# A change to a kernel

A Trainium2 kernel in raw Bass. Each change is traced through the code before it is run; then its result is given, and at the end why.

## The inputs

From the reference program:

~~~python
D_MODEL = 1024
BATCH = 1
SEQ = 256
DEPTH = 2
N_A_LAYERS = DEPTH // 2
N_B_LAYERS = DEPTH - N_A_LAYERS
N_DENSE = (DEPTH + 1) // 2
N_MOE = DEPTH // 2
D_RNN = D_MODEL
N_LRU_BLOCKS = 8
LRU_BW = D_RNN // N_LRU_BLOCKS
CONV_W = 4
LRU_C = 8.0
N_HEADS = 16
HEAD_DIM = 64
D_ATTN = N_HEADS * HEAD_DIM
Q_BLOCK = 128
D_FF = 2816
N_EXPERTS = 8
TOP_K = 2
D_EXP = 3584
EPS = 1e-6
kernel_name = "yoco_rglru_fox_moe_hybrid"
_drawn_inputs = setup_inputs
def setup_inputs(seed: int = 0) -> dict:
    key = jax.random.key(seed)
    ks = jax.random.split(key, 24)
    f32 = jnp.float32
    def nrm(k, shape, fan_in):
        return jax.random.normal(k, shape, f32) * (fan_in ** -0.5)
    x = jax.random.normal(ks[0], (BATCH, SEQ, D_MODEL), f32)
    norm_g = 1.0 + 0.02 * jax.random.normal(ks[1], (DEPTH, 2, D_MODEL), f32)
    lru_w_in = nrm(ks[2], (N_A_LAYERS, D_MODEL, 2 * D_RNN), D_MODEL)
    lru_conv_w = nrm(ks[3], (N_A_LAYERS, CONV_W, D_RNN), CONV_W)
    lru_conv_b = 0.02 * jax.random.normal(ks[4], (N_A_LAYERS, D_RNN), f32)
    lru_gate_w = nrm(ks[5], (N_A_LAYERS, 2, N_LRU_BLOCKS, LRU_BW, LRU_BW), LRU_BW)
    lru_gate_b = 0.1 * jax.random.normal(ks[6], (N_A_LAYERS, 2, D_RNN), f32)
    u = jax.random.uniform(ks[7], (N_A_LAYERS, D_RNN), f32, minval=0.9, maxval=0.999)
    s = u ** (1.0 / LRU_C)
    lru_lambda = jnp.log(s) - jnp.log1p(-s)
    lru_w_out = nrm(ks[8], (N_A_LAYERS, D_RNN, D_MODEL), D_RNN)
    kv_norm_g = 1.0 + 0.02 * jax.random.normal(ks[9], (D_MODEL,), f32)
    w_kvf = nrm(ks[10], (D_MODEL, 2 * D_ATTN + N_HEADS), D_MODEL)
    b_f = 3.0 + 0.5 * jax.random.normal(ks[11], (N_HEADS,), f32)
    fox_w_qg = nrm(ks[12], (N_B_LAYERS, D_MODEL, 2 * D_ATTN), D_MODEL)
    fox_w_o = nrm(ks[13], (N_B_LAYERS, D_ATTN, D_MODEL), D_ATTN)
    mlp_w_gu = nrm(ks[14], (N_DENSE, D_MODEL, 2 * D_FF), D_MODEL)
    mlp_w_down = nrm(ks[15], (N_DENSE, D_FF, D_MODEL), D_FF)
    moe_router = nrm(ks[16], (N_MOE, D_MODEL, N_EXPERTS), D_MODEL)
    moe_w_gu = nrm(ks[17], (N_MOE, N_EXPERTS, D_MODEL, 2 * D_EXP), D_MODEL)
    moe_w_down = nrm(ks[18], (N_MOE, N_EXPERTS, D_EXP, D_MODEL), D_EXP)
    final_norm_g = 1.0 + 0.02 * jax.random.normal(ks[19], (D_MODEL,), f32)
    return {"x": x, "norm_g": norm_g, "lru_w_in": lru_w_in, "lru_conv_w": lru_conv_w,
            "lru_conv_b": lru_conv_b, "lru_gate_w": lru_gate_w, "lru_gate_b": lru_gate_b,
            "lru_lambda": lru_lambda, "lru_w_out": lru_w_out, "kv_norm_g": kv_norm_g,
            "w_kvf": w_kvf, "b_f": b_f, "fox_w_qg": fox_w_qg, "fox_w_o": fox_w_o,
            "mlp_w_gu": mlp_w_gu, "mlp_w_down": mlp_w_down, "moe_router": moe_router,
            "moe_w_gu": moe_w_gu, "moe_w_down": moe_w_down, "final_norm_g": final_norm_g}
def setup_inputs(seed=0):
    import zlib
    import numpy as np
    out = dict(_drawn_inputs(seed))
    spreads = {}
    factors = {'kv_norm_g': 3.728, 'final_norm_g': 2.83}
    for name, (base, spread) in spreads.items():
        noise = np.random.default_rng([zlib.crc32(name.encode()), seed]).standard_normal(out[name].shape)
        drawn = base * np.exp(spread * noise) if base else spread * noise
        out[name] = __import__('jax').numpy.asarray(drawn.astype(out[name].dtype))
    for name, factor in factors.items():
        out[name] = (out[name] * factor).astype(out[name].dtype)
    return out
~~~

## The kernel

This version passes the check below. Parts that the changes do not touch are left out, as marked.

~~~python
from contextlib import ExitStack
import concourse.bass as bass
from concourse import mybir
P = 128
D = 1024
T = 256
NT = T // P
KD = D // P
NHEADS = 16
HD = D // NHEADS
D_FF = 2816
D_EXP = 3584
NE = 8
# ... lines 14 to 17 left out
UW = 2048
RAW = 6
SPL = 3
LEAD = SPL - 1
HALF = D // 2
PS = 3
U_XB, U_GB, U_OUT = 0, 4, 8
PAIRS = D_FF // (2 * P)
U_FF = 12
# ... lines 27 to 37 stand in the diff
    f32, f32r, bf16, i32 = mybir.dt.float32, mybir.dt.float32r, mybir.dt.bfloat16, mybir.dt.int32
    ALU, ACT, AX = mybir.AluOpType, mybir.ActivationFunctionType, mybir.AxisListType
    ctx = ExitStack()
    with ctx:
        def sb(name, shape, dt=f32, into=ctx):
            return into.enter_context(nc.sbuf_tensor(name, shape, dt))
        def sem(name):
            return ctx.enter_context(nc.semaphore(name))
        raw = sb("raw", [P, RAW, UW])
        w_hi = sb("w_hi", [P, SPL, UW], f32r)
        w_lo = sb("w_lo", [P, SPL, UW], f32r)
        act_hi = sb("act_hi", [P, KD, T], f32r)
        act_lo = sb("act_lo", [P, KD, T], f32r)
# ... lines 51 to 53 left out
        xs = sb("xs", [P, NT, D])
        ident = sb("ident", [P, P])
        ident_bf = sb("ident_bf", [P, P], bf16)
        ones = sb("ones", [P, T])
        upto = sb("upto", [P, P])
        before = sb("before", [P, P])
        maskf = sb("maskf", [P, P])
        mask_bf = sb("mask_bf", [P, P], bf16)
        iota = sb("iota", [P, P])
# ... lines 63 to 75 left out
        neghalf = sb("neghalf", [P, NT])
        lam_s = sb("lam_s", [P, 8, KD])
        m4ls = sb("m4ls", [P, KD])
        negmax = sb("negmax", [P, PS, NT])
        psums = sb("psums", [P, PS, NT])
        pinv = sb("pinv", [P, PS, NT])
        route = sb("route", [P, 12, NT, NE])
# ... lines 83 to 93 stand in the diff
            rc = sb("rc", [P, KD, T], f32, lru)
            gelu = sb("gelu", [P, KD, T], f32, lru)
            gate_w = sb("gate_w", [P, 2 * KD, P], f32, lru)
            i_sb = sb("i_sb", [P, 2, 2, T], f32, lru)
        th = xs[:, :, :].rearrange("p t d -> p (t d)").rearrange("p (c n) -> p c n", c=KD)
# ... lines 99 to 106 left out
            prob = sb("prob", [P, PS, 3 * P], f32, att)
            prob_T = sb("prob_T", [P, 2, 3 * P], f32, att)
        tg = th
# ... lines 110 to 124 stand in the diff
        smallw_loaded, gfin_loaded, stored = (sem(n) for n in ("smallw_loaded", "gfin_loaded", "stored"))
        blank, consts, consts_v = sem("blank"), sem("consts"), sem("consts_v")
        rows_T, cols_ready = sem("rows_T"), sem("cols_ready")
        small_hi, small_lo = sem("small_hi"), sem("small_lo")
        lam_abs, lam_exp = sem("lam_abs"), sem("lam_exp")
        sq_act, sq_dve, msq_ready, rstd_ready, xs_ready = (sem(n) for n in ("sq_act", "sq_dve", "msq_ready", "rstd_ready", "xs_ready"))
        norm_T, act_hi_done, act_lo_done = sem("norm_T"), sem("act_hi_done"), sem("act_lo_done")
        link_v = sem("link_v")
        pad_ready, xb_ready, tap0_ready, xc_ready, gates_done = (sem(n) for n in ("pad_ready", "xb_ready", "tap0_ready", "xc_ready", "gates_done"))
        sig_done, loga_ready, decay_done, bx_done, sqrt_done, gelu_done = (sem(n) for n in ("sig_done", "loga_ready", "decay_done", "bx_done", "sqrt_done", "gelu_done"))
        yl_ready, alt_hi_done, alt_lo_done, x_added = (sem(n) for n in ("yl_ready", "alt_hi_done", "alt_lo_done", "x_added"))
        silu_done, h_done, hid_hi_done, hid_lo_done = (sem(n) for n in ("silu_done", "h_done", "hid_hi_done", "hid_lo_done"))
        f_done, f_abs, f_exp, c_blank, c_ready, c_hi_done, c_lo_done, c_sel_ready = (sem(n) for n in ("f_done", "f_abs", "f_exp", "c_blank", "c_ready", "c_hi_done", "c_lo_done", "c_sel_ready"))
        k_ready, v_ready, q_ready, tg_ready = (sem(n) for n in ("k_ready", "v_ready", "q_ready", "tg_ready"))
        s_done, s_ready, p_exp, p_norm, pt_done, pt_ready, pv_done, o_ready = (sem(n) for n in ("s_done", "s_ready", "p_exp", "p_norm", "pt_done", "pt_ready", "pv_done", "o_ready"))
# ... lines 140 to 146 stand in the diff
            return w.rearrange("(k p) n -> p k n", p=P)[:, :, bass.ds(c * 256, 256)]
        def square(w, col_half, k_half):
            return w.rearrange("(k p) n -> p k n", p=P)[:, 4 * k_half:4 * k_half + 4, HALF * col_half:HALF * col_half + HALF]
# ... lines 150 to 152 left out
        e_gu = moe_w_gu[0].rearrange("e (k p) n -> e p k n", p=P)
        e_dn = moe_w_down[0].rearrange("e (k p) n -> e p k n", p=P)
# ... lines 155 to 160 left out
        def _(sp):
            def load(u, n, width, src):
                if not (isinstance(n, int) and u + RAW * n < RAW):
                    sp.wait_ge(lo_done, units(u, n) - RAW + 1)
                dst = raw[:, u % RAW, :].rearrange("p (k n) -> p k n", n=width)
# ... lines 166 to 190 left out
            for c in range(4):
                load(U_V + c, 0, HALF, square(w_kvf[:, D:2 * D], c // 2, c % 2))
            for c in range(8):
                load(U_Q + c, 0, 256, cols256(w_qg, c))
# ... lines 195 to 209 stand in the diff
                    load(U_MOE + k, J6 * j, width, src)
            with sp.Fori(0, NE) as j:
                expert(j, j, 0, JU)
            expert(NE, 0, 0, LEAD)
            sp.wait_ge(njobs_ready, 1)
            jobs = sp.value_load(njobs[0:1, 0:1], min_val=NE, max_val=2 * NE)
# ... lines 216 to 226 left out
        def _(pool):
# ... lines 228 to 242 left out
            g.affine_select(out=maskf[:], in_=maskf[:], compare_op=ALU.is_ge, fill=NEG, base=0,
                            pattern=[[-1, P]], channel_multiplier=1).then_inc(consts, 1)
            def norm_scale(n):
                pool.wait_ge(sq_act, n + 1)
                pool.wait_ge(sq_dve, n + 1)
# ... lines 248 to 265 stand in the diff
            a = nc.scalar
            def split_hi(u, n=0):
                act.wait_ge(raw_full[u % RAW], raw_count(u, n))
                if not (isinstance(n, int) and u + RAW * n < SPL):
                    act.wait_ge(unit_used, units(u, n) - SPL + 1)
                a.activation(w_hi[:, u % SPL, :], raw[:, u % RAW, :], ACT.Copy).then_inc(hi_done, 1)
            def squares(n):
                a.activation(xs[:, 0, :], x[:, 0, :], ACT.Square, accum_out=ss[:, n, 0:1]).then_inc(sq_act, 1)
            def norm_hi(m, gain, hi, lo_before=None):
                for c in range(KD):
# ... lines 276 to 280 left out
                    a.activation(hi[:, c, :], bank[c // 2][:, (c % 2) * T:(c % 2 + 1) * T], ACT.Copy,
                                 scale=cols[:, gain + c:gain + c + 1]).then_inc(act_hi_done, 1)
# ... lines 283 to 303 left out
            def decays(h):
                part = slice(4 * h, 4 * h + 4)
# ... lines 306 to 311 left out
            for k in range(U_FF):
# ... lines 313 to 338 left out
                if k in (7, 8):
                    for c in (2 * k - 14, 2 * k - 13):
                        act.wait_ge(yl_ready, c + 1)
                        a.activation(alt_hi[:, 2 * c:2 * c + 2, :], gelu[:, 2 * c:2 * c + 2, :], ACT.Copy).then_inc(alt_hi_done, 1)
# ... lines 343 to 346 left out
            norm_hi(1, R_NORM + KD, act_hi)
            split_hi(U_FF + LEAD)
            def ff_silu(u_gate, n, p, m):
# ... lines 350 to 359 stand in the diff
            split_hi(U_FF + 2 + LEAD)
            with act.Fori(0, (PAIRS - 1) // 2) as i:
                for m in (1, 2):
# ... lines 363 to 366 left out
                    act.wait_ge(unit_used, units(u, i))
# ... lines 368 to 377 left out
            for k in range(1, 13):
# ... lines 379 to 387 left out
                if k in (6, 8):
                    half = (k - 6) // 2
# ... lines 390 to 428 left out
            a.activation(alt_hi[:].rearrange("p c n -> p (c n)"), xs[:].rearrange("p t d -> p (t d)"), ACT.Copy).then_inc(xs_hi_done, 1)
            norm_hi(3, R_NORM + 3 * KD, act_hi)
            act.wait_ge(v1_ready, 1)
            for t in range(NT):
                a.activation(route[:, 5, t, :], route[:, 0, t, :], ACT.Exp, bias=rcol[:, 0, t:t + 1]).then_inc(e_ready, 1)
            def tokens_hi(j):
                for c in range(KD):
                    if c % 4 == 0:
# ... lines 437 to 471 stand in the diff
            v = nc.vector
            chain = [0]
            def link(ins):
                chain[0] += 1
                ins.then_inc(link_v, 1)
                dve.wait_ge(link_v, chain[0])
            def split_lo(u, n=0):
                dve.wait_ge(hi_done, units(u, n) + 1)
                v.tensor_tensor(w_lo[:, u % SPL, :], raw[:, u % RAW, :], w_hi[:, u % SPL, :].bitcast(f32),
                                ALU.subtract).then_inc(lo_done, 1)
            def squares(n):
                v.tensor_tensor_reduce(out=xs[:, 1, :], in0=x[:, 1, :], in1=x[:, 1, :], scale=1.0, scalar=0.0,
                                       op0=ALU.mult, op1=ALU.add, accum_out=ss[:, n, 1:2]).then_inc(sq_dve, 1)
# ... lines 485 to 506 left out
            def log_sigmoid(s, z_min, out_scale, out):
                link(v.scalar_tensor_tensor(out=s(5), in0=s(5), scalar=1.0, in1=s(3), op0=ALU.add, op1=ALU.mult))
                link(v.scalar_tensor_tensor(out=s(5), in0=s(5), scalar=-2.0, in1=z_min, op0=ALU.mult, op1=ALU.add))
                link(v.tensor_scalar(out, s(5), out_scale, None, ALU.mult))
            def add_to_x(count_sem, banks, halves=(0, 1)):
                for t in range(NT):
                    for half in halves:
                        part = x[:, t, HALF * half:HALF * half + HALF]
                        v.tensor_tensor(part, part, banks(t, half), ALU.add).then_inc(count_sem, 1)
# ... lines 516 to 521 stand in the diff
            for row in (0, 32, 64, 96):
                v.tensor_copy(head_1[row:row + NHEADS, :], ident[row:row + NHEADS, row:row + NHEADS]).then_inc(consts_v, 1)
            dve.wait_ge(rows_T, 1)
            link(v.tensor_copy(cols[:], bank[7][:, 0:R_END]))
            lam = cols[:, R_LAM:R_LAM + KD]
            v.scalar_tensor_tensor(out=lam_s[:, 0, :], in0=lam, scalar=-1.0, in1=lam, op0=ALU.mult,
# ... lines 528 to 539 left out
            def gated(c):
                part = slice(2 * c, 2 * c + 2)
                dve.wait_ge(gelu_done, c + 1)
                v.tensor_tensor(gelu[:, part, :], gelu[:, part, :], rc[:, part, :], ALU.mult).then_inc(yl_ready, 1)
            def gated_lo(c):
                part = slice(2 * c, 2 * c + 2)
                dve.wait_ge(alt_hi_done, c + 1)
                v.tensor_tensor(alt_lo[:, part, :], gelu[:, part, :], alt_hi[:, part, :].bitcast(f32), ALU.subtract).then_inc(alt_lo_done, 1)
            for k in range(U_FF):
# ... lines 549 to 563 left out
                if k in (4, 5):
                    h = k - 4
                    part = slice(4 * h, 4 * h + 4)
# ... lines 567 to 569 left out
                if k in (5, 6):
                    h = k - 5
                    part = slice(4 * h, 4 * h + 4)
# ... lines 573 to 602 left out
            dve.wait_ge(unit_used, U_OUT + 4)
# ... lines 604 to 607 left out
            norm_lo(1, R_NORM + KD, act_hi, act_lo)
            split_lo(U_FF + LEAD)
            split_lo(U_FF + 1 + LEAD)
            def ff_hid(u_up, n, p, m):
                dve.wait_ge(silu_done, p + 1)
# ... lines 613 to 621 stand in the diff
                for m in (1, 2):
                    u = U_FF + 3 * m - 1
                    split_lo(u + 1 + LEAD, i)
# ... lines 625 to 627 left out
            dve.wait_ge(unit_used, U_K)
# ... lines 629 to 669 left out
            for i in range(NHEADS + 6):
# ... lines 671 to 691 left out
                if i >= 7 and i % 2 == 1:
                    hp = (i - 7) // 2
                    dve.wait_ge(alt_hi_done, 4 + hp + 1)
                    v.scalar_tensor_tensor(out=alt_lo[:, hp, :], in0=q_T[:, hp, :], scalar=0.5, in1=alt_hi[:, hp, :].bitcast(f32),
                                           op0=ALU.mult, op1=ALU.subtract).then_inc(alt_lo_done, 1)
            for k in range(4):
                if k == 2:
                    dve.wait_ge(unit_used, U_O + 2)
                    add_to_x(x_added, lambda t, half: bank[2 * half + t][:], (0,))
                split_lo(U_O + k + LEAD)
            dve.wait_ge(unit_used, U_O + 4)
            add_to_x(x_added, lambda t, half: bank[2 * half + t][:], (1,))
            dve.wait_ge(x_added, 12)
# ... lines 705 to 711 stand in the diff
            dve.wait_ge(logits_done, 1)
            v.tensor_copy(logit_T[:], bank[4][0:NE, 0:T]).then_inc(logitT_ready, 1)
            dve.wait_ge(logits_done, 2)
            link(v.tensor_copy(both(LOG), bank[5][:, 0:NT * NE].rearrange("p (t e) -> p t e", t=NT)))
            for t in range(NT):
                last = v.max(top8[:, t, :], route[:, LOG, t, :])
            link(last)
            v.tensor_scalar(rcol[:, 0, :], top8[:, :, 0], -1.0, None, ALU.mult).then_inc(v1_ready, 1)
# ... lines 720 to 724 left out
            link(v.tensor_scalar(rcol[:, 2, :], rcol[:, 1, :], -1.0, 2.0, ALU.mult, ALU.add))
            for t in range(NT):
                last = v.scalar_tensor_tensor(out=route[:, INC, t, :], in0=route[:, INC, t, :], scalar=rcol[:, 2, t:t + 1],
                                              in1=route[:, EQ, t, :], op0=ALU.is_le, op1=ALU.mult)
            link(last)
# ... lines 730 to 756 stand in the diff
                        dve.wait_ge(tok_hi_done, KD * j + c + 4)
                    part = (slice(None), c // 2, slice((c % 2) * P, (c % 2 + 1) * P))
# ... lines 759 to 813 stand in the diff
            for t in range(NT):
                v.scalar_tensor_tensor(out=xs[:, t, :], in0=x[:, t, :], scalar=rstd[:, 4, t:t + 1], in1=gfin_bc[:],
                                       op0=ALU.mult, op1=ALU.mult).then_inc(out_ready, 1)
        @block.tensor
        def _(pe):
            t_ = nc.tensor
            def mm3(dst, l_hi, l_lo, r_hi, r_lo, start, stop):
                t_.matmul(dst, l_lo, r_hi, start=start, stop=False)
                t_.matmul(dst, l_hi, r_lo, start=False, stop=False)
                return t_.matmul(dst, l_hi, r_hi, start=False, stop=stop)
# ... lines 824 to 835 left out
            def moving_unit(u, a_hi, a_lo, k_half, dst, before_k=None):
                unit_ready(u)
                for k in range(4):
                    kk = 4 * k_half + k
# ... lines 840 to 849 left out
            def transpose_x(n):
                for t in range(NT):
                    pe.wait_ge(xs_ready, 2 * n + t + 1)
                    for c in range(KD):
                        dst = bank[c // 2][:, (c % 2) * T + t * P:(c % 2) * T + (t + 1) * P]
# ... lines 855 to 940 left out
            for i in range(NHEADS + 3):
                if i < NHEADS:
# ... lines 943 to 949 left out
                    for t in range(NT):
                        keys, queries = slice(0, P * (t + 1)), slice(P * t, P * (t + 1))
                        dst = bank[i % 2][:, P * t:P * t + P * (t + 1)]
# ... lines 953 to 1001 left out
            t_.matmul(bank[5][:, 2 * NE:3 * NE], ones[:, 0:P], m1, start=False, stop=True).then_inc(rank_done, 1)
            src_hi = alt_hi[:].rearrange("p c n -> p (c n)")
            src_lo = alt_lo[:].rearrange("p c n -> p (c n)")
            def gather():
                for c in range(KD):
                    dst = bank[6 + c // 4][:, (c % 4) * P:(c % 4 + 1) * P]
                    for t in range(NT):
                        w = slice(t * D + c * P, t * D + (c + 1) * P)
                        t_.matmul(dst, src_lo[:, w], sel[:, t, :], start=(t == 0), stop=False)
# ... lines 1011 to 1047 stand in the diff
            gather()
            keep_warm(7, 3)
            pe.wait_ge(njobs_ready, 1)
# ... lines 1051 to 1091 stand in the diff
def kernel(**inputs):
    import numpy as _np
    import concourse.bacc as _bacc
    from concourse.bass_utils import run_bass_kernel_spmd as _run
# ... lines 1096 to 1105 left out
~~~

## The check

Each version is built for the chip and then run in the instruction-level simulator with its race detector on. The run must end, and the outputs must be finite and agree with the reference within bounds. A version can fail by a data race, a semaphore race, a deadlock, NaN or inf, wrong values, a read of memory that it has not written, or a refusal by the build. The simulator fills memory that was never written with NaN and refuses most reads of bytes that still belong to an earlier tile. The race detector takes semaphore waits and drains, with what follows from them, as order. Queue order serves between TensorE's matmuls and transposes, except in the row-tile case below; on another engine it does not order a compute instruction's write after an earlier compute instruction's read, whatever the distance. It also counts as data races, when nothing orders them, two engines on one PSUM bank and 32-partition quadrant, reads included; two matmuls from different row tiles of one tiling mode into one bank and quadrant; and two Pool instructions in which different Q7 cores both read or both write the same 16 partitions, the cores being counted from each operand's start partition. A wait on an engine's compute instruction covers its earlier compute instructions. Most reads of SBUF or PSUM bytes last written under another tensor's name are refused, padding included.

## Change 1, to the kernel above

~~~diff
--- before.py
+++ after.py
@@ -27,11 +27,17 @@
 U_K = U_FF + 3 * PAIRS
 U_V, U_Q, U_G, U_O = U_K + 4, U_K + 8, U_K + 12, U_K + 16
 U_MOE = U_O + 4
-CH = D_EXP // 512
-JU = 6 * CH
+JU = 42
 J6 = JU // RAW
+NPAIR = 4
+WIDE = 1024
+G_AT, U_AT, D_AT = (0, 8, 20, 32), (4, 12, 24, 34), (16, 28, 36, 40)
+GU_UNITS, D_UNITS = (4, 4, 4, 2), (4, 4, 4, 2)
+T_AFTER = (11, 23, 33, 39)
+TOK_AFTER = 37
+ROWS = 17 * P
+PAD = 8
 R_NORM, R_KVN, R_CB, R_CW, R_GB, R_LAM, R_END = 0, 32, 40, 48, 80, 96, 104
-SLOT_COLS = 2 * NE + 1
 def yoco_kernel(nc, x_in, norm_g, lru_w_in, lru_conv_w, lru_conv_b, lru_gate_w, lru_gate_b, lru_lambda,
                 lru_w_out, kv_norm_g, w_kvf, b_f, fox_w_qg, fox_w_o, mlp_w_gu, mlp_w_down,
                 moe_router, moe_w_gu, moe_w_down, final_norm_g, out):
@@ -83,11 +89,17 @@
         top8 = sb("top8", [P, NT, 8])
         rcol = sb("rcol", [P, 4, NT])
         logit_T = sb("logit_T", [NE, T])
-        slot_of = sb("slot_of", [P, NT, SLOT_COLS])
-        gate_of = sb("gate_of", [P, NT, SLOT_COLS])
+        slot0 = sb("slot0", [P, NT])
+        pick = sb("pick", [P, 2, NT, NE])
+        row_f = sb("row_f", [P, 4, 2, NT])
+        row_i = sb("row_i", [P, 2, NT], i32)
+        prod = sb("prod", [P, 2, NT, NE])
+        gate_t = sb("gate_t", [P, 2, NT])
+        first_row = sb("first_row", [P, NT, NE])
+        zeros = sb("zeros", [P, D])
         njobs_f = sb("njobs_f", [P, 2])
         njobs = sb("njobs", [P, 1], i32)
-        gslot = sb("gslot", [P, 1])
+        sb("pad_to_64_bytes", [P, PAD])
         with ExitStack() as lru:
             xb_pad = sb("xb_pad", [P, KD, T + CONV_W - 1], f32, lru)
             xc = sb("xc", [P, KD, T], f32, lru)
@@ -110,15 +122,18 @@
         with ExitStack() as ffn:
             hid_hi = sb("hid_hi", [P, 2, 512], f32r, ffn)
             hid_lo = sb("hid_lo", [P, 2, 512], f32r, ffn)
-            silu = sb("silu", [P, 512], f32, ffn)
-            hid = sb("hid", [P, 512], f32, ffn)
-            y_hi = sb("y_hi", [P, D], f32r, ffn)
-            y_lo = sb("y_lo", [P, D], f32r, ffn)
+            silu = sb("silu", [P, WIDE], f32, ffn)
+            hid = sb("hid", [P, WIDE], f32, ffn)
+            tok = sb("tok", [P, D], f32, ffn)
+            y_sb = sb("y_sb", [P, D], f32, ffn)
             sel = sb("sel", [P, NT, P], f32r, ffn)
-            sel_g = sb("sel_g", [P, NT, P], f32, ffn)
-            sel_T = sb("sel_T", [P, T], f32r, ffn)
             gfin_bc = sb("gfin_bc", [P, D], f32, ffn)
-        bank = [ctx.enter_context(nc.psum_tensor(f"bank{i}", [P, 512], f32)) for i in range(8)]
+            gmoe_bc = sb("gmoe_bc", [P, D], f32, ffn)
+            xs_g = sb("xs_g", [P, NT, D], f32, ffn)
+        banks2 = [ctx.enter_context(nc.psum_tensor(f"bank{2 * i}_{2 * i + 1}", [P, WIDE], f32)) for i in range(4)]
+        bank = [banks2[i // 2][:, (i % 2) * 512:(i % 2 + 1) * 512] for i in range(8)]
+        tok_rows = nc.dram_tensor("tok_rows", (ROWS, D), f32, kind="Internal").ap()
+        y_rows = nc.dram_tensor("y_rows", (ROWS, D), f32, kind="Internal").ap()
         raw_full = [sem(f"raw_full{i}") for i in range(RAW)]
         hi_done, lo_done, unit_used = sem("hi_done"), sem("lo_done"), sem("unit_used")
         x_loaded, rows_loaded, bf_loaded, gatew_loaded = (sem(n) for n in ("x_loaded", "rows_loaded", "bf_loaded", "gatew_loaded"))
@@ -140,7 +155,9 @@
         logits_done, logitT_ready, v1_ready, e_ready, mask_ready, rank_done, njobs_ready = (sem(n) for n in ("logits_done", "logitT_ready", "v1_ready", "e_ready", "mask_ready", "rank_done", "njobs_ready"))
         xs_hi_done, src_ready, moe_blank = sem("xs_hi_done"), sem("src_ready"), sem("moe_blank")
         sel_built, gathered, tok_hi_done, tok_lo_done = (sem(n) for n in ("sel_built", "gathered", "tok_hi_done", "tok_lo_done"))
-        selg_T, selT_ready, yhi_done, ylo_done, scattered, moe_added = (sem(n) for n in ("selg_T", "selT_ready", "yhi_done", "ylo_done", "scattered", "moe_added"))
+        zeros_ready, tok_blank, gmoe_loaded, xsg_ready, rows_ready, tok_sent = (sem(n) for n in ("zeros_ready", "tok_blank", "gmoe_loaded", "xsg_ready", "rows_ready", "tok_sent"))
+        tok_loaded, tok_T, y_free, y_stored, y_all_stored, moe_added = (sem(n) for n in ("tok_loaded", "tok_T", "y_free", "y_stored", "y_all_stored", "moe_added"))
+        y_back = [[sem(f"y_back{t}{c}") for c in range(2)] for t in range(NT)]
         e_silu, e_h, e_T, e_hid_hi, e_hid_lo = (sem(n) for n in ("e_silu", "e_h", "e_T", "e_hid_hi", "e_hid_lo"))
         out_ready = sem("out_ready")
         def cols256(w, c):
@@ -195,15 +212,16 @@
             for c in range(4):
                 load(U_O + c, 0, HALF, square(w_o, c // 2, c % 2))
             def expert_unit(e, k):
-                c, part = (0, k // 2) if k < 4 else ((k - 4) // 6 + 1, (k - 4) % 6 // 2)
-                if k >= JU - 2:
-                    c, part = CH, 2
-                half = k % 2
-                if part < 2:
-                    lo = part * D_EXP + 512 * c
-                    return e_gu[e][:, 4 * half:4 * half + 4, lo:lo + 512], 512
-                lo = 4 * (c - 1) + 2 * half
-                return e_dn[e][:, lo:lo + 2, :], D
+                for p in range(NPAIR):
+                    n = GU_UNITS[p]
+                    for at, part in ((G_AT[p], 0), (U_AT[p], D_EXP)):
+                        if at <= k < at + n:
+                            kt, width = (2, WIDE) if n == 4 else (4, 512)
+                            lo = part + WIDE * p
+                            return e_gu[e][:, kt * (k - at):kt * (k - at) + kt, lo:lo + width], width
+                    if D_AT[p] <= k < D_AT[p] + D_UNITS[p]:
+                        lo = 8 * p + 2 * (k - D_AT[p])
+                        return e_dn[e][:, lo:lo + 2, :], D
             def expert(j, e, first, last):
                 for k in range(first, last):
                     src, width = expert_unit(e, k)
@@ -248,18 +266,43 @@
                 g.tensor_scalar(msq[:, n, :], ss[:, n, :], 1.0 / D, EPS, ALU.mult, ALU.add).then_inc(msq_ready, 1)
                 pool.wait_ge(msq_ready, n + 1)
                 g.tensor_tensor(rstd[:, n, :], msq[:, n, :], neghalf[:], ALU.pow).then_inc(rstd_ready, 1)
+            g.memset(zeros[:], 0.0).then_inc(zeros_ready, 1)
             norm_scale(0)
             for j in range(KD // 2):
                 pool.wait_ge(sig_done, 4 * (j + 1))
                 part = xc[:, 2 * j:2 * j + 2, :]
                 g.tensor_tensor(part, i_sb[:, j % 2, :, :], part, ALU.mult).then_inc(bx_done, 1)
             norm_scale(1)
+            pool.wait_ge(zeros_ready, 1)
+            for b in range(ROWS // P):
+                pool.dma_start(tok_rows[b * P:(b + 1) * P, :], zeros[:]).then_inc(tok_blank, 16)
             norm_scale(2)
             norm_scale(3)
+            pool.dma_start(gmoe_bc[:], norm_g[1, 1].partition_broadcast(P)).then_inc(gmoe_loaded, 16)
             pool.dma_start(gfin_bc[:], final_norm_g.partition_broadcast(P)).then_inc(gfin_loaded, 16)
             pool.wait_ge(xs_hi_done, 1)
             g.tensor_tensor(alt_lo[:].rearrange("p c n -> p (c n)"), xs[:].rearrange("p t d -> p (t d)"),
                             alt_hi[:].rearrange("p c n -> p (c n)").bitcast(f32), ALU.subtract).then_inc(src_ready, 1)
+            pool.wait_ge(gmoe_loaded, 16)
+            for t in range(NT):
+                g.tensor_tensor(xs_g[:, t, :], xs[:, t, :], gmoe_bc[:], ALU.mult).then_inc(xsg_ready, 1)
+            g.memset(y_sb[:, 0:1], 0.0).then_inc(y_stored, 1)
+            pool.wait_ge(tok_blank, 16 * (ROWS // P))
+            pool.wait_ge(rows_ready, 1)
+            pool.wait_ge(xsg_ready, NT)
+            for t in range(NT):
+                for c in range(2):
+                    g.indirect_dma_start(out=tok_rows[:, :], out_offset=bass.IndirectOffsetOnAxis(ap=row_i[:, c, t:t + 1], axis=0),
+                                         in_=xs_g[:, t, :], in_offset=None).then_inc(tok_sent, 16)
+            pool.wait_ge(tok_sent, 4 * 16)
+            jobs = pool.value_load(njobs[0:1, 0:1], min_val=NE, max_val=2 * NE)
+            pool.wait_ge(y_stored, 16 * jobs + 1)
+            g.memset(zeros[:, 0:1], 0.0).then_inc(y_all_stored, 1)
+            pool.wait_ge(y_all_stored, 1)
+            for t in range(NT):
+                for c, into in enumerate((xs, xs_g)):
+                    g.indirect_dma_start(out=into[:, t, :], out_offset=None, in_=y_rows[:, :],
+                                         in_offset=bass.IndirectOffsetOnAxis(ap=row_i[:, c, t:t + 1], axis=0)).then_inc(y_back[t][c], 16)
             norm_scale(4)
         @block.scalar
         def _(act):
@@ -350,10 +393,10 @@
                 act.wait_ge(unit_used, units(u_gate, n) + 1)
                 if not (isinstance(p, int) and p == 0):
                     act.wait_ge(h_done, p)
-                a.activation(silu[:], bank[4 + 2 * (m % 2)][:], ACT.Silu).then_inc(silu_done, 1)
+                a.activation(silu[:, 0:512], bank[4 + 2 * (m % 2)][:], ACT.Silu).then_inc(silu_done, 1)
             def ff_hid(p, m):
                 act.wait_ge(h_done, p + 1)
-                a.activation(hid_hi[:, m % 2, :], hid[:], ACT.Copy).then_inc(hid_hi_done, 1)
+                a.activation(hid_hi[:, m % 2, :], hid[:, 0:512], ACT.Copy).then_inc(hid_hi_done, 1)
             ff_silu(U_FF, 0, 0, 0)
             split_hi(U_FF + 1 + LEAD)
             ff_hid(0, 0)
@@ -437,35 +480,40 @@
                         act.wait_ge(gathered, 2 * j + c // 4 + 1)
                     a.activation(act_hi[:, c // 2, (c % 2) * P:(c % 2 + 1) * P], bank[6 + c // 4][:, (c % 4) * P:(c % 4 + 1) * P],
                                  ACT.Copy, scale=cols[:, R_NORM + 3 * KD + c:R_NORM + 3 * KD + c + 1]).then_inc(tok_hi_done, 1)
-            def y_hi_part(j):
-                act.wait_ge(unit_used, U_MOE + JU * j)
-                act.wait_ge(selT_ready, j + 1)
-                for half in range(2):
-                    a.activation(y_hi[:, HALF * half:HALF * half + HALF], bank[half][:], ACT.Copy, scale=gslot[:, 0:1]).then_inc(yhi_done, 1)
+            def silu_pair(j, p, k):
+                act.wait_ge(unit_used, U_MOE + JU * j + k)
+                if p:
+                    act.wait_ge(e_h, NPAIR * j + p)
+                n = 256 * GU_UNITS[p]
+                a.activation(silu[:, 0:n], banks2[0][:, 0:n], ACT.Silu).then_inc(e_silu, 1)
+            def hid_hi_pair(j, p):
+                act.wait_ge(e_T, NPAIR * j + p + 1)
+                n = 256 * GU_UNITS[p]
+                a.activation(hid_hi[:].rearrange("p b n -> p (b n)")[:, 0:n], banks2[3][:, 0:n], ACT.Copy).then_inc(e_hid_hi, 1)
             tokens_hi(0)
-            act.wait_ge(moe_blank, 2)
+            act.wait_ge(tok_sent, 4 * 16)
             act.wait_ge(njobs_ready, 1)
             jobs = act.value_load(njobs[0:1, 0:1], min_val=NE, max_val=2 * NE)
             with act.Fori(0, jobs) as j:
                 for k in range(JU):
-                    c = (k - 2) // 6 if k >= 2 else 0
-                    if k == 0:
-                        y_hi_part(j)
-                    if k == 2 or (k >= 6 and k % 6 == 0 and k // 6 < CH):
-                        c = k // 6
-                        act.wait_ge(unit_used, U_MOE + JU * j + k)
-                        if c:
-                            act.wait_ge(e_h, CH * j + c)
-                        a.activation(silu[:], bank[2][:], ACT.Silu).then_inc(e_silu, 1)
-                    if (k >= 6 and k % 6 == 0) or k == JU - 3:
-                        c = k // 6 - 1 if k < JU - 3 else CH - 1
-                        act.wait_ge(e_T, CH * j + c + 1)
-                        a.activation(hid_hi[:, c % 2, :], bank[4 + c % 2][:], ACT.Copy).then_inc(e_hid_hi, 1)
-                    if k == JU - 2:
-                        tokens_hi(j + 1)
+                    for p in range(NPAIR):
+                        if k == U_AT[p]:
+                            silu_pair(j, p, k)
+                    if k == 10:
+                        act.dma_start(tok[:], tok_rows[bass.ds(P * j + P, P), :]).then_inc(tok_loaded, 16)
                     split_hi(U_MOE + k + LEAD, J6 * j)
-            y_hi_part(jobs)
-            act.wait_ge(moe_added, 4 * jobs + 4)
+                    for p in range(NPAIR):
+                        if k == T_AFTER[p] + 1:
+                            hid_hi_pair(j, p)
+                    if k == TOK_AFTER + 1:
+                        act.wait_ge(tok_T, j + 1)
+                        a.activation(act_hi[:, 0:4, :].rearrange("p c n -> p (c n)"), banks2[3][:], ACT.Copy).then_inc(tok_hi_done, 1)
+                act.wait_ge(unit_used, U_MOE + JU * j + JU)
+                act.wait_ge(y_stored, 16 * j + 1)
+                a.activation(y_sb[:], banks2[2][:], ACT.Copy).then_inc(y_free, 1)
+                act.wait_ge(y_free, j + 2)
+                act.dma_start(y_rows[bass.ds(P * j, P), :], y_sb[:]).then_inc(y_stored, 16)
+            act.wait_ge(moe_added, 2)
             squares(4)
         @block.vector
         def _(dve):
@@ -516,6 +564,8 @@
             dve.wait_ge(x_loaded, 32)
             squares(0)
             dve.wait_ge(consts, 5)
+            for e in range(NE):
+                v.memset(first_row[:, :, e:e + 1], float(P * e))
             v.tensor_copy(ident_bf[:], ident[:]).then_inc(consts_v, 1)
             v.tensor_copy(mask_bf[:], maskf[:]).then_inc(consts_v, 1)
             link(v.memset(head_1[:], 0.0))
@@ -613,9 +663,9 @@
                 dve.wait_ge(unit_used, units(u_up, n) + 1)
                 if not (isinstance(p, int) and p == 0):
                     dve.wait_ge(hid_lo_done, p)
-                v.tensor_tensor(hid[:], silu[:], bank[5 + 2 * (m % 2)][:], ALU.mult).then_inc(h_done, 1)
+                v.tensor_tensor(hid[:, 0:512], silu[:, 0:512], bank[5 + 2 * (m % 2)][:], ALU.mult).then_inc(h_done, 1)
                 dve.wait_ge(hid_hi_done, p + 1)
-                v.tensor_tensor(hid_lo[:, m % 2, :], hid[:], hid_hi[:, m % 2, :].bitcast(f32), ALU.subtract).then_inc(hid_lo_done, 1)
+                v.tensor_tensor(hid_lo[:, m % 2, :], hid[:, 0:512], hid_hi[:, m % 2, :].bitcast(f32), ALU.subtract).then_inc(hid_lo_done, 1)
             ff_hid(U_FF + 1, 0, 0, 0)
             split_lo(U_FF + 2 + LEAD)
             with dve.Fori(0, (PAIRS - 1) // 2) as i:
@@ -705,7 +755,7 @@
             squares(3)
             scale_x(3)
             norm_lo(4, R_NORM + 3 * KD, act_hi, act_lo)
-            LOG, GT, EQ, MASK, INC, EXP, GATE, OFF = range(8)
+            LOG, GT, EQ, MASK, INC, EXP, GATE, OFF, SPILL, SLOT = range(10)
             both = lambda n: route[:, n, :, :]
             def per_token(col):
                 return col.to_broadcast([P, NT, NE])
@@ -730,27 +780,42 @@
             v.tensor_tensor(both(MASK), both(INC), both(GT), ALU.add).then_inc(mask_ready, 1)
             dve.wait_ge(mask_ready, 1)
             v.tensor_scalar(both(OFF), both(MASK), 1000.0, -1000.0, ALU.mult, ALU.add)
-            v.memset(gate_of[:, :, 2 * NE:], 0.0)
-            v.memset(slot_of[:, :, 2 * NE:], -1000.0)
+            for t in range(NT):
+                last = v.tensor_tensor_scan(prod[:, 0, t, :], ones[:, 0:NE], route[:, MASK, t, :], 0.0, ALU.mult, ALU.add)
+            link(last)
+            for c in range(2):
+                last = v.scalar_tensor_tensor(out=pick[:, c, :, :], in0=prod[:, 0, :, :], scalar=float(c + 1), in1=both(MASK),
+                                              op0=ALU.is_equal, op1=ALU.mult)
+            link(last)
+            dve.wait_ge(rank_done, 1)
+            rank = bank[5][:, 0:NT * NE].rearrange("p (t e) -> p t e", t=NT)
+            link(v.tensor_tensor(slot0[:].rearrange("p (t o) -> p t o", o=1), route[:, OFF, :, 0:1], rank[:, :, 0:1], ALU.add))
+            for t in range(NT):
+                last = v.tensor_scalar(sel[:, t, :], iota[:], slot0[:, t:t + 1], None, ALU.is_equal)
+            last.then_inc(sel_built, 1)
+            v.tensor_scalar(route[:, SPILL, :, :], rank, float(P), float(P * (NE - 1)), ALU.is_ge, ALU.mult)
+            link(v.tensor_tensor(route[:, SLOT, :, :], first_row[:], rank, ALU.add))
+            link(v.tensor_tensor(route[:, SLOT, :, :], route[:, SLOT, :, :], route[:, SPILL, :, :], ALU.add))
+            for c in range(2):
+                last = v.tensor_tensor(prod[:, c, :, :], pick[:, c, :, :], route[:, SLOT, :, :], ALU.mult)
+            link(last)
+            link(v.tensor_reduce(row_f[:, 0, :, :], prod[:], AX.X, ALU.add))
+            v.tensor_copy(row_i[:], row_f[:, 0, :, :]).then_inc(rows_ready, 1)
+            link(v.tensor_reduce(njobs_f[:, 0:1], bank[5][:, NT * NE:NT * NE + NE], AX.X, ALU.max))
+            link(v.tensor_scalar(njobs_f[:, 1:2], njobs_f[:, 0:1], float(P), float(NE), ALU.is_gt, ALU.mult))
+            v.tensor_scalar(njobs[:], njobs_f[:, 1:2], float(NE), None, ALU.add).then_inc(njobs_ready, 1)
+            v.memset(banks2[2][:], 0.0).then_inc(y_free, 1)
             dve.wait_ge(e_ready, 2)
             link(v.tensor_tensor(both(GATE), both(EXP), both(MASK), ALU.mult))
             link(v.tensor_reduce(rcol[:, 3, :], both(GATE), AX.X, ALU.add))
             link(v.reciprocal(rcol[:, 1, :], rcol[:, 3, :]))
-            for t in range(NT):
-                for first in (0, NE):
-                    v.tensor_scalar(gate_of[:, t, first:first + NE], route[:, GATE, t, :], rcol[:, 1, t:t + 1], None, ALU.mult)
-            dve.wait_ge(rank_done, 1)
-            link(v.tensor_tensor(slot_of[:, :, 0:NE], both(OFF), bank[5][:, 0:NT * NE].rearrange("p (t e) -> p t e", t=NT), ALU.add))
-            link(v.tensor_scalar(slot_of[:, :, NE:2 * NE], slot_of[:, :, 0:NE], float(P), None, ALU.subtract))
-            link(v.tensor_reduce(njobs_f[:, 0:1], bank[5][:, NT * NE:NT * NE + NE], AX.X, ALU.max))
-            link(v.tensor_scalar(njobs_f[:, 1:2], njobs_f[:, 0:1], float(P), float(NE), ALU.is_gt, ALU.mult))
-            v.tensor_scalar(njobs[:], njobs_f[:, 1:2], float(NE), None, ALU.add).then_inc(njobs_ready, 1)
-            def build_sel(j):
-                for t in range(NT):
-                    slot, gate = slot_of[:, t, bass.ds(j, 1)], gate_of[:, t, bass.ds(j, 1)]
-                    v.tensor_scalar(sel[:, t, :], iota[:], slot, None, ALU.is_equal)
-                    last = v.tensor_scalar(sel_g[:, t, :], iota[:], slot, gate, ALU.is_equal, ALU.mult)
-                last.then_inc(sel_built, 1)
+            for c in range(2):
+                last = v.tensor_tensor(prod[:, c, :, :], pick[:, c, :, :], both(GATE), ALU.mult)
+            link(last)
+            link(v.tensor_reduce(row_f[:, 1, :, :], prod[:], AX.X, ALU.add))
+            for c in range(2):
+                last = v.tensor_tensor(gate_t[:, c, :], row_f[:, 1, c, :], rcol[:, 1, :], ALU.mult)
+            link(last)
             def tokens_lo(j):
                 for c in range(KD):
                     if c % 4 == 0:
@@ -759,55 +824,38 @@
                     v.scalar_tensor_tensor(out=act_lo[part], in0=bank[6 + c // 4][:, (c % 4) * P:(c % 4 + 1) * P],
                                            scalar=cols[:, R_NORM + 3 * KD + c:R_NORM + 3 * KD + c + 1],
                                            in1=act_hi[part].bitcast(f32), op0=ALU.mult, op1=ALU.subtract).then_inc(tok_lo_done, 1)
-            def y_lo_part(j):
-                for half in range(2):
-                    dve.wait_ge(yhi_done, 2 * j + half + 1)
-                    cut = slice(HALF * half, HALF * half + HALF)
-                    v.scalar_tensor_tensor(out=y_lo[:, cut], in0=bank[half][:], scalar=gslot[:, 0:1],
-                                           in1=y_hi[:, cut].bitcast(f32), op0=ALU.mult, op1=ALU.subtract).then_inc(ylo_done, 1)
-            def add_scattered(j):
-                for half in range(2):
-                    for t in range(NT):
-                        dve.wait_ge(scattered, 4 * j + 2 * half + t + 1)
-                        part = x[:, t, HALF * half:HALF * half + HALF]
-                        v.tensor_tensor(part, part, bank[4 + 2 * half + t][:], ALU.add).then_inc(moe_added, 1)
-            build_sel(0)
-            v.memset(sel_T[:].bitcast(i32), 0)
-            v.memset(gslot[:], 0.0).then_inc(selT_ready, 1)
-            v.memset(bank[0][:], 0.0).then_inc(moe_blank, 1)
-            v.memset(bank[1][:], 0.0).then_inc(moe_blank, 1)
             tokens_lo(0)
             jobs = dve.value_load(njobs[0:1, 0:1], min_val=NE, max_val=2 * NE)
             with dve.Fori(0, jobs) as j:
                 for k in range(JU):
-                    if k == 0:
-                        y_lo_part(j)
-                    if k == 4 or (k >= 8 and k % 6 == 2 and k // 6 < CH):
-                        c = 0 if k == 4 else k // 6
-                        dve.wait_ge(e_silu, CH * j + c + 1)
-                        dve.wait_ge(unit_used, U_MOE + JU * j + k)
-                        if c:
-                            dve.wait_ge(e_T, CH * j + c)
-                        v.tensor_tensor(hid[:], silu[:], bank[3][:], ALU.mult).then_inc(e_h, 1)
-                    if k == 5:
-                        add_scattered(j)
-                    if (k >= 6 and k % 6 == 0) or k == JU - 3:
-                        c = k // 6 - 1 if k < JU - 3 else CH - 1
-                        dve.wait_ge(e_hid_hi, CH * j + c + 1)
-                        v.tensor_tensor(hid_lo[:, c % 2, :], bank[4 + c % 2][:], hid_hi[:, c % 2, :].bitcast(f32),
-                                        ALU.subtract).then_inc(e_hid_lo, 1)
-                    if k == 9:
-                        dve.wait_ge(selg_T, j + 1)
-                        v.tensor_reduce(gslot[:], bank[6][:, 0:T], AX.X, ALU.add)
-                        v.tensor_scalar(sel_T[:], bank[6][:, 0:T], 0.0, None, ALU.is_gt).then_inc(selT_ready, 1)
-                    if k == 20:
-                        build_sel(j + 1)
-                    if k == JU - 2:
-                        tokens_lo(j + 1)
+                    for p in range(NPAIR):
+                        if k == U_AT[p] + GU_UNITS[p]:
+                            dve.wait_ge(e_silu, NPAIR * j + p + 1)
+                            dve.wait_ge(unit_used, U_MOE + JU * j + k)
+                            if p:
+                                dve.wait_ge(e_T, NPAIR * j + p)
+                            n = 256 * GU_UNITS[p]
+                            v.tensor_tensor(hid[:, 0:n], silu[:, 0:n], banks2[1][:, 0:n], ALU.mult).then_inc(e_h, 1)
                     split_lo(U_MOE + k + LEAD, J6 * j)
-            y_lo_part(jobs)
-            add_scattered(jobs)
-            dve.wait_ge(moe_added, 4 * jobs + 4)
+                    for p in range(NPAIR):
+                        if k == T_AFTER[p] + 1:
+                            dve.wait_ge(e_hid_hi, NPAIR * j + p + 1)
+                            n = 256 * GU_UNITS[p]
+                            v.tensor_tensor(hid_lo[:].rearrange("p b n -> p (b n)")[:, 0:n], banks2[3][:, 0:n],
+                                            hid_hi[:].rearrange("p b n -> p (b n)")[:, 0:n].bitcast(f32), ALU.subtract).then_inc(e_hid_lo, 1)
+                    if k == TOK_AFTER + 1:
+                        dve.wait_ge(tok_hi_done, KD + j + 1)
+                        v.tensor_tensor(act_lo[:, 0:4, :].rearrange("p c n -> p (c n)"), banks2[3][:],
+                                        act_hi[:, 0:4, :].rearrange("p c n -> p (c n)").bitcast(f32), ALU.subtract).then_inc(tok_lo_done, 1)
+            for t in range(NT):
+                for c, back in enumerate((xs, xs_g)):
+                    dve.wait_ge(y_back[t][c], 16)
+                    last = v.scalar_tensor_tensor(out=x[:, t, :], in0=back[:, t, :], scalar=gate_t[:, c, t:t + 1], in1=x[:, t, :],
+                                                  op0=ALU.mult, op1=ALU.add)
+                    if c == 0:
+                        link(last)
+                last.then_inc(moe_added, 2 if t == 0 else 1)
+            dve.wait_ge(moe_added, 3)
             squares(4)
             dve.wait_ge(rstd_ready, 5)
             dve.wait_ge(gfin_loaded, 16)
@@ -1011,37 +1059,41 @@
                         last = t_.matmul(dst, src_hi[:, w], sel[:, t, :], start=False, stop=(t == NT - 1))
                     if c % 4 == 3:
                         last.then_inc(gathered, 1)
-            def scatter(j):
-                pe.wait_ge(ylo_done, 2 * j + 2)
-                for half in range(2):
-                    w = slice(HALF * half, HALF * half + HALF)
-                    for t in range(NT):
-                        dst = bank[4 + 2 * half + t][:]
-                        t_.matmul(dst, sel_T[:, t * P:(t + 1) * P], y_lo[:, w], start=True, stop=False)
-                        t_.matmul(dst, sel_T[:, t * P:(t + 1) * P], y_hi[:, w], start=False, stop=True).then_inc(scattered, 1)
-            def expert_in(u, n, dst, k_half):
+            def expert_in(u, n, i, p, dst):
                 unit_ready(u, n)
-                for k in range(4):
-                    kk = 4 * k_half + k
+                kt = 2 if GU_UNITS[p] == 4 else 4
+                width = 2048 // kt
+                for k in range(kt):
+                    kk = kt * i + k
                     s = (slice(None), kk // 2, slice((kk % 2) * P, (kk % 2 + 1) * P))
-                    w = slice(k * 512, k * 512 + 512)
-                    last = mm3(dst[:], act_hi[s], act_lo[s], w_hi[:, u % SPL, w], w_lo[:, u % SPL, w], kk == 0, kk == KD - 1)
+                    for half in range(width // 512):
+                        w = slice(k * width + half * 512, k * width + half * 512 + 512)
+                        last = mm3(dst[half], act_hi[s], act_lo[s], w_hi[:, u % SPL, w], w_lo[:, u % SPL, w], kk == 0, kk == KD - 1)
                 last.then_inc(unit_used, 1)
-            def expert_out(u, n, c, k_half):
+            def expert_out(u, n, i, p):
                 unit_ready(u, n)
                 for k in range(2):
-                    h = slice((2 * k_half + k) * P, (2 * k_half + k + 1) * P)
+                    h = (slice(None), (2 * i + k) // 4, slice((2 * i + k) % 4 * P, (2 * i + k) % 4 * P + P))
                     for half in range(2):
                         w = slice(k * D + half * HALF, k * D + half * HALF + HALF)
-                        first, final = c == 0 and k_half == 0 and k == 0, c == CH - 1 and k_half == 1 and k == 1
-                        last = mm3(bank[half][:], hid_hi[:, c % 2, h], hid_lo[:, c % 2, h],
-                                   w_hi[:, u % SPL, w], w_lo[:, u % SPL, w], first, final)
+                        first, final = p == 0 and i == 0 and k == 0, p == NPAIR - 1 and i == 1 and k == 1
+                        last = mm3(bank[4 + half], hid_hi[h], hid_lo[h], w_hi[:, u % SPL, w], w_lo[:, u % SPL, w], first, final)
                 last.then_inc(unit_used, 1)
-            def hidden_T(j, c):
-                pe.wait_ge(e_h, CH * j + c + 1)
-                for n in range(4):
-                    last = t_.transpose(bank[4 + c % 2][:, n * P:(n + 1) * P], hid[:, n * P:(n + 1) * P], ident[:])
+            def hidden_T(j, p):
+                pe.wait_ge(e_h, NPAIR * j + p + 1)
+                if p == NPAIR - 1:
+                    pe.wait_ge(tok_lo_done, KD + j + 1)
+                elif p:
+                    pe.wait_ge(e_hid_lo, NPAIR * j + p)
+                for n in range(2 * GU_UNITS[p]):
+                    last = t_.transpose(banks2[3][:, n * P:(n + 1) * P], hid[:, n * P:(n + 1) * P], ident[:])
                 last.then_inc(e_T, 1)
+            def tokens_T(j):
+                pe.wait_ge(tok_loaded, 16 * j + 16)
+                pe.wait_ge(e_hid_lo, NPAIR * j + NPAIR - 1)
+                for n in range(KD):
+                    last = t_.transpose(banks2[3][:, n * P:(n + 1) * P], tok[:, n * P:(n + 1) * P], ident[:])
+                last.then_inc(tok_T, 1)
             pe.wait_ge(src_ready, 1)
             keep_warm(5)
             pe.wait_ge(sel_built, 1)
@@ -1051,41 +1103,30 @@
             jobs = pe.value_load(njobs[0:1, 0:1], min_val=NE, max_val=2 * NE)
             with pe.Fori(0, jobs) as j:
                 n = J6 * j
-                pe.wait_ge(tok_lo_done, KD * j + 4)
-                for c in range(CH):
-                    u = U_MOE + (6 * c - 2 if c else 0)
-                    if c:
-                        pe.wait_ge(e_silu, CH * j + c)
-                    expert_in(u, n, bank[2], 0)
-                    if c == 0:
-                        pe.wait_ge(tok_lo_done, KD * j + KD)
-                    expert_in(u + 1, n, bank[2], 1)
-                    if c == 1:
-                        pe.wait_ge(moe_added, 4 * j + 4)
-                    if c:
-                        hidden_T(j, c - 1)
-                    expert_in(u + 2, n, bank[3], 0)
-                    expert_in(u + 3, n, bank[3], 1)
-                    if c == 0:
-                        scatter(j)
-                    if c == 1:
-                        for t in range(NT):
-                            last = t_.transpose(bank[6][:, t * P:(t + 1) * P], sel_g[:, t, :], ident[:])
-                        last.then_inc(selg_T, 1)
-                    if c:
-                        pe.wait_ge(e_hid_lo, CH * j + c)
-                        expert_out(u + 4, n, c - 1, 0)
-                        if c == CH - 1:
-                            hidden_T(j, c)
-                            pe.wait_ge(sel_built, j + 2)
-                            pe.wait_ge(selT_ready, j + 2)
-                            gather()
-                        expert_out(u + 5, n, c - 1, 1)
-                pe.wait_ge(e_hid_lo, CH * j + CH)
-                expert_out(U_MOE + JU - 2, n, CH - 1, 0)
-                expert_out(U_MOE + JU - 1, n, CH - 1, 1)
-            pe.wait_ge(tok_lo_done, KD * jobs + KD)
-            scatter(jobs)
+                pe.wait_ge(tok_lo_done, j + 4)
+                for k in range(JU):
+                    u = U_MOE + k
+                    if k == 2:
+                        pe.wait_ge(tok_lo_done, j + KD)
+                    for p in range(NPAIR):
+                        if k == G_AT[p] and p:
+                            pe.wait_ge(e_silu, NPAIR * j + p)
+                        if k == U_AT[p] and p:
+                            pe.wait_ge(e_h, NPAIR * j + p)
+                        if k == D_AT[p]:
+                            pe.wait_ge(e_hid_lo, NPAIR * j + p + 1)
+                            if p == 0:
+                                pe.wait_ge(y_free, j + 1)
+                        if G_AT[p] <= k < G_AT[p] + GU_UNITS[p]:
+                            expert_in(u, n, k - G_AT[p], p, (bank[0], bank[1]))
+                        if U_AT[p] <= k < U_AT[p] + GU_UNITS[p]:
+                            expert_in(u, n, k - U_AT[p], p, (bank[2], bank[3]))
+                        if D_AT[p] <= k < D_AT[p] + D_UNITS[p]:
+                            expert_out(u, n, k - D_AT[p], p)
+                        if k == T_AFTER[p]:
+                            hidden_T(j, p)
+                    if k == TOK_AFTER:
+                        tokens_T(j)
 _INS = ["x", "norm_g", "lru_w_in", "lru_conv_w", "lru_conv_b", "lru_gate_w", "lru_gate_b", "lru_lambda", "lru_w_out",
         "kv_norm_g", "w_kvf", "b_f", "fox_w_qg", "fox_w_o", "mlp_w_gu", "mlp_w_down", "moe_router", "moe_w_gu",
         "moe_w_down", "final_norm_g"]
~~~

### Trace

1. The hunks, in order.
 - Constants: `JU = 42`, unit tables `G_AT/U_AT/D_AT`, `ROWS = 2176`.
 - SBUF: `slot0`, `pick`, `row_f`, `row_i`, `prod`, `gate_t`, `first_row`, `zeros`; `slot_of`, `gate_of`, `gslot` go.
 - ffn scope: wider `silu`/`hid`; `tok`, `y_sb`, `gmoe_bc`, `xs_g`. PSUM becomes four two-bank tensors, with `bank[i]` as slices. DRAM gains `tok_rows`, `y_rows`.
 - Semaphores for those paths.
 - SP: new `expert_unit`.
 - Pool: zero fill, `xs_g`, scatter, `value_load(njobs)`, final gather.
 - Act: pairs, `tok` load, `y_sb` store.
 - DVE: row indices, weighted add, new loop.
 - PE: new loop, with `tokens_T`.

2. Unit tables. Pairs take gate 0-3, 8-11, 20-23, 32-33; up 4-7, 12-15, 24-27, 34-35; down 16-19, 28-31, 36-39, 40-41. That covers 0 to 41 once. Down rows are 8·3 + 4 = 28 blocks of 128 = 3584, and gate columns 3·1024 + 512 = 3584. `J6` = 7 is whole. The shapes agree.

3. Space. The listed ffn tensors come to 4+4+4+4+4+4+1+4+4+8 = 41 KiB. The printed lru tensors are about 8.1+8+8+8+8+4 = 44 KiB. If the scopes share addresses, the ffn scope does not set the height. The total cannot be formed.

4. Rows. `first_row` + rank, plus 896 when rank ≥ 128: expert 7, rank 130 gives 896+130+896 = 1922, which is job 15 row 2. The maximum is 2047, inside 2176. The prefetch at `P * j + P`, j = 15, reads 2048-2175, which the zero fill wrote. Within one scatter every token has its own row, so indices are unique, as the Trainium skill's DMA page demands.

5. Does the scatter collide with the zero fill? Pool waits `tok_blank` at 16·17 first, and `rows_ready` and `xsg_ready` before reading `row_i` and `xs_g`. Act loads `tok_rows` only after `wait_ge(tok_sent, 4 * 16)`. Those lines order it.

6. Expert loop, j = 0. PE at k = 8 waits `e_silu` 1, given by Act at k = 4 after units 0-3. DVE at k = 8 waits `unit_used` for units 0-7; by k = 7 it has split through unit 9. PE after unit 11 transposes on `e_h` 1. Act at k = 12 splits unit 14, needing unit 11 used, then waits `e_T` 1. PE reaches unit 16 with `e_hid_lo` 1 from DVE at k = 12. No cycle there.

7. Late part of the trip. After unit 37 `tokens_T` waits `e_hid_lo` 3, given by DVE at k = 34. At k = 38 Act splits unit 40 (needs 37 used), copies tokens, and DVE gives `tok_lo_done`. `hidden_T(j, 3)` after unit 39 waits that, so banks 6 and 7 are free. At k = 40 Act and DVE split unit 42, needing 39 used, and produce the last `hid`. Unit 41 then ends. A deadlock does not appear.

8. Can `tok_lo_done` at `j + 4` pass too soon for j = 1? It is 5 with 8 already counted, but `hidden_T(0, 3)` waited `KD + 1` = 9 earlier on PE. The new `act_hi` and `act_lo` are ordered by that line.

9. `y_free` has two incrementers. DVE's memset makes it 1; Act's copy comes only after `unit_used` through unit 41, which PE reaches after `y_free` 1. `y_stored`: Pool gives 1, Act waits 1 before job 0's store, 17 before job 1's copy. One store is in flight at a time, so no mixed counts.

10. The end of the sum. Pool waits `y_stored` at `16 * jobs + 1` before the gathers into `xs` and `xs_g`. Earlier readers of `xs_g` are the scatters (`tok_sent` 64). DVE waits each `y_back` semaphore and uses `link` between the two additions. `moe_added` goes 0, 2, 3; Act's wait of 2 covers t = 0, DVE's of 3 covers both.

11. Now `njobs`, whose readers need DVE's last write: `v.tensor_scalar(njobs[:], ...).then_inc(njobs_ready, 1)`. SP, Act and PE each have `wait_ge(njobs_ready, 1)`. DVE reads it later itself; the intervening `link(...)` waits on later DVE instructions cover the write.

12. Does Pool have an order? Its lines are `pool.wait_ge(tok_sent, 4 * 16)` followed directly by `jobs = pool.value_load(njobs[0:1, 0:1], ...)`. There is no wait on `njobs_ready`. The other waits must supply it or nothing does.

13. Take them in turn. `rows_ready` is raised by `v.tensor_copy(row_i[:], ...)`, which DVE issues before the reduce, the compare and the `njobs` write; a wait covers earlier instructions, not these three later ones. `xsg_ready`, `y_stored`... the first is Pool's own, and the second is waited only after the load. `tok_blank` and `gmoe_loaded` are DMA counts independent of `njobs`. `tok_sent` counts four scatters issued after `rows_ready`; they depend on `row_i` and `xs_g`, never on `njobs`. So no path runs from the DVE write to the Pool read.

14. Timing would usually let DVE win: the scatters cost at least about 2 µs each by the DMA page, against three tiny DVE operations. The value would then be right, but elapsed time is not order. The removed design had no Pool reader of `njobs`, so the missing wait belongs to this change.

15. Remaining places. The `zeros` memset after `tok_blank` is safe. The two-bank reads by Act and DVE are on PSUM with one PSUM input each. `keep_warm`'s default bank stands in left-out lines, so nothing is concluded against the memset of `banks2[2]`.

16. Weighing: the loop, counts and indices hold. The one fault found is the unordered pair DVE write of `njobs` / Pool `value_load`, present on every schedule since it lacks any wait. A detector built on waits is expected to report it as a data race; the residual doubt is whether a register load is tracked as an SBUF read.

Verdict before the run: it fails with a data race (chance of passing: 14 in 100).

### Result

The version failed with a data race.

~~~text
RaceCondition: Single-core race (core 0)
READ(njobs) without proper synchronization with prior op WRITE(njobs) which is DVE instruction #407, but this READ is only synchronized with DVE instructions through #404.
Prior Instruction I-2632 : DVE TensorScalarPtr wait:S[link_v]>=77 out=[dt.int32@njobs_set:[[1, 128], [1, 1]]] in=[dt.float32@njobs_f_set+1:[[2, 128], [1, 1]], 8] op0=AluOpType.add reverse0=False op1=AluOpType.bypass reverse1=False apply_transpose=False is_tensor_scalar_addr=False is_scalar_tensor_tensor=False is_tensor_tensor_scan=False negate_second_output=False  update:S[njobs_ready]++1
Current Instruction I-1097 :  PL TensorLoad wait:S[tok_sent]>=64 out=[R[Pool_tmp_load_njobs_1096]] in=[dt.int32@njobs_set:[[1, 1], [1, 1]]] 
~~~

## Trying a fix

Steps 12 and 13 found this fault: the reader, Pool's `TensorLoad` of `njobs`, carries the wait `tok_sent` >= 64, and Pool's earlier wait on `rows_ready` covers DVE only through #404, the `row_i` copy, while the write is #407, which raises `njobs_ready`. A repair must put a wait on that semaphore before Pool's `value_load`.

~~~diff
--- before.py
+++ after.py
@@ -296,4 +296,5 @@
                                          in_=xs_g[:, t, :], in_offset=None).then_inc(tok_sent, 16)
             pool.wait_ge(tok_sent, 4 * 16)
+            pool.wait_ge(njobs_ready, 1)
             jobs = pool.value_load(njobs[0:1, 0:1], min_val=NE, max_val=2 * NE)
             pool.wait_ge(y_stored, 16 * jobs + 1)
~~~

`njobs_ready` is raised once, by the write itself, so the new wait orders Pool's load after it. DVE reaches that write through `rank_done` and its own links, none of which needs Pool's later gathers, so no cycle arises. The count is never raised again. The remaining risk is a fault that the early stop hid: the new two-bank memset beside `keep_warm`, whose bank is left out, or a reuse of bytes across the scopes. Chance of passing: 66 in 100.

The patched version passed the check.

The run confirms that the added wait cures the fault. It adds no more order than the load needs and gives up no part of the change; the patched version was not run on a chip. The "must" before the patch is too strict: a wait that covers a DVE instruction issued after the `njobs` write would order the load too. The check reports no further fault, so the bank and scope risks in the forecast did not show.

## Why change 1 failed

A wait on the semaphore of a compute instruction covers that instruction and the earlier compute instructions of that engine, none issued later. The rule comes from the check's statement. Before the change each printed reader on another engine had its own wait on `njobs_ready`, and Pool did not read the count.

A chip is exposed too: the Trainium skill's architecture page says engines meet only through semaphores and calls unsynced access a real hazard. A stale 16 for a true 8 would wait for 257 where `y_stored` ends at 129; a stale 8 for 16 would gather early. Neither was run.

The trace in hindsight. The verdict was right. Steps 12 and 13 decided it. One detail is false, without bearing on the verdict: step 7 has Act and DVE produce the last `hid` at k = 40, but DVE writes it at k = 36, and k = 40 gives the last `hid_hi` and `hid_lo`. Step 16's doubt whether the register load is tracked as a read is settled: the detector reports the TensorLoad. Step 3 leaves the space total open; the failing version was built and run, so it fits. Step 15 leaves `keep_warm` open on left-out lines; the patched version, which differs by one wait on Pool, passed with them, so the check finds no fault there. Step 14's guess that DVE would usually finish first is not run on a chip. The trace named no second fault.

To carry over. When a change gives another engine a `value_load` of a computed count, look for a wait ahead of that load which covers the write, directly or through other waits: for example on the write's own semaphore, or on that of a compute instruction or a drain the writer issued later. A wait on an instruction the writer issued earlier does not cover it, even with long DMAs in between.
